# A change to a kernel

A Trainium2 kernel in raw Bass. Each change is traced through the code before it is run; then its result is given, and at the end why.

## The inputs

From the reference program:

~~~python
D_MODEL = 1024
BATCH = 1
SEQ = 2048
DEPTH = 1
C_CONV = 512
CONV_WIDTH = 31
N_HEADS = 8
HEAD_DIM = 64
H_IDX = 8
D_IDX = 64
TOPK_MAX = 256
Q_BLOCK = 128
D_FF = 2816
N_BRANCH = 2
RMS_EPS = 1e-6
LN_EPS = 1e-5
IN_SIZES = (2 * C_CONV, N_HEADS * HEAD_DIM, HEAD_DIM, HEAD_DIM, H_IDX * D_IDX, D_IDX, H_IDX, N_BRANCH * D_MODEL)
N_IN = 2 * C_CONV + N_HEADS * HEAD_DIM + 2 * HEAD_DIM + H_IDX * D_IDX + D_IDX + H_IDX + N_BRANCH * D_MODEL
kernel_name = "hybrid_conformer_conv_dsa_gated_block"
_drawn_inputs = setup_inputs
def setup_inputs(seed: int = 0) -> dict:
    key = jax.random.key(seed)
    ks = jax.random.split(key, 20)
    f32 = jnp.float32
    def nrm(k, shape, fan_in):
        return jax.random.normal(k, shape, f32) * (fan_in ** -0.5)
    def gain(k, shape):
        return 1.0 + 0.02 * jax.random.normal(k, shape, f32)
    return {
        "x": jax.random.normal(ks[0], (BATCH, SEQ, D_MODEL), f32),
        "norm_mix": gain(ks[1], (DEPTH, D_MODEL)),
        "w_in": nrm(ks[2], (DEPTH, D_MODEL, N_IN), D_MODEL),
        "b_gate": 0.02 * jax.random.normal(ks[3], (DEPTH, N_BRANCH * D_MODEL), f32),
        "conv_w": nrm(ks[4], (DEPTH, CONV_WIDTH, C_CONV), CONV_WIDTH),
        "conv_b": 0.02 * jax.random.normal(ks[5], (DEPTH, C_CONV), f32),
        "conv_ln_g": gain(ks[6], (DEPTH, C_CONV)),
        "conv_ln_b": 0.02 * jax.random.normal(ks[7], (DEPTH, C_CONV), f32),
        "w_conv_out": nrm(ks[8], (DEPTH, C_CONV, D_MODEL), C_CONV),
        "w_attn_out": nrm(ks[9], (DEPTH, N_HEADS * HEAD_DIM, D_MODEL), N_HEADS * HEAD_DIM),
        "w_out": nrm(ks[10], (DEPTH, D_MODEL, D_MODEL), D_MODEL),
        "norm_ffn": gain(ks[11], (DEPTH, D_MODEL)),
        "w_ffn_gate": nrm(ks[12], (DEPTH, D_MODEL, D_FF), D_MODEL),
        "w_ffn_up": nrm(ks[13], (DEPTH, D_MODEL, D_FF), D_MODEL),
        "w_ffn_down": nrm(ks[14], (DEPTH, D_FF, D_MODEL), D_FF),
        "norm_final": gain(ks[15], (D_MODEL,)),
    }
def setup_inputs(seed=0):
    import zlib
    import numpy as np
    out = dict(_drawn_inputs(seed))
    spreads = {}
    factors = {'b_gate': 8.0,
     'conv_b': 4.221,
     'conv_ln_g': 6.853,
     'conv_ln_b': 8.0,
     'norm_ffn': 4.074,
     'norm_final': 2.862}
    for name, (base, spread) in spreads.items():
        noise = np.random.default_rng([zlib.crc32(name.encode()), seed]).standard_normal(out[name].shape)
        drawn = base * np.exp(spread * noise) if base else spread * noise
        out[name] = __import__('jax').numpy.asarray(drawn.astype(out[name].dtype))
    for name, factor in factors.items():
        out[name] = (out[name] * factor).astype(out[name].dtype)
    return out
~~~

## The kernel

This version passes the check below. Parts that the changes do not touch are left out, as marked.

~~~python
import concourse.bass as bass
from concourse import mybir
from concourse.bass import ds
from contextlib import ExitStack
def build_block(nc, A):
    f32, f32r = mybir.dt.float32, mybir.dt.float32r
    i32 = mybir.dt.int32
    ALU, ACT, AX = mybir.AluOpType, mybir.ActivationFunctionType, mybir.AxisListType
    P = 128
    SEQ, D = A["x"].shape[1], A["x"].shape[2]
    CC = A["conv_b"].shape[1]
    TAPS = A["conv_w"].shape[1]
    DFF = A["w_ffn_gate"].shape[2]
    HEADS, DH, TOPK = 8, 64, 256
    RMS_EPS, LN_EPS = 1e-6, 1e-5
    ROWS = 512
    GROUPS = SEQ // ROWS
    RT = ROWS // P
# ... lines 19 to 47 left out
    BASE, TOTAL = {}, 0
# ... lines 49 to 63 left out
    def place_in(g, n):
        return KEYS_FIRST.index(n) if g == 0 else n
# ... lines 66 to 103 left out
    def units(b):
        n = (b + 1) * P
        return [(s, min(512, n - s)) for s in range(0, n, 512)]
    IDX_UNITS = [sum(HEADS * len(units(b)) for b in blocks(g) if picks(b)) for g in range(GROUPS)]
# ... lines 108 to 120 left out
    gb_dram = nc.dram_tensor("gate_b_scratch", (GROUPS, P, KD, ROWS), f32, kind="Internal").ap()
    ma_dram = nc.dram_tensor("conv_branch_scratch", (GROUPS, P, KD, ROWS), f32, kind="Internal").ap()
    x1_dram = nc.dram_tensor("x1_scratch", (GROUPS, P, RT, D), f32, kind="Internal").ap()
    kept_dram = nc.dram_tensor("split_weights_scratch", (KEPT, P, 2, 1024), f32, kind="Internal").ap()
    qs_dram = nc.dram_tensor("q_scratch", (GROUPS, P, HEADS, ROWS), f32, kind="Internal").ap()
    ctx = ExitStack()
    with ctx:
        def sb(name, shape, dt):
            return ctx.enter_context(nc.sbuf_tensor(name, shape, dt))
        def region(first, second):
            with nc.sbuf_tensor(*first) as a:
                pass
            return a, sb(*second)
        def sem(name):
            return ctx.enter_context(nc.semaphore(name))
        attn, HT = region(("attn", [P, 2 * KD * ROWS], f32), ("HT", [P, 2, KD, ROWS], f32r))
# ... lines 137 to 144 stand in the diff
        DIAG = YS[:, 0, 0:2 * P].rearrange("p (t n) -> p t n", t=2)
        M = QI[:, :, :].rearrange("p (m a) n -> p m (a n)", m=2)
        ATS = QI[:, :, :].rearrange("p (m a) n -> p m a n", m=2)
        KH = sb("KH", [P, SEQ], f32r)
        KL = sb("KL", [P, SEQ], f32r)
        IH = sb("IH", [P, SEQ], f32r)
        IL = sb("IL", [P, SEQ], f32r)
        VV = sb("VV", [P, SEQ // P, 2, DH], f32r)
        WS = sb("WS", [P, 2, 2, 1024], f32r)
        RAW, W3 = region(("RAW", [P, 2, 1024], f32), ("W3", [P, 2, 1024], f32r))
        TMP, PT = region(("TMP", [P, 4, 512], f32), ("PT", [P, 2, 2, 512], f32r))
        W_SIZE = KC * (ROWS + TAPS - 1) + KC * ROWS + KD * ROWS
# ... lines 157 to 159 left out
        GW = ROWS + TAPS - 1
        GLU = W[:, 0:KC * GW].rearrange("p (c n) -> p c n", c=KC)
        ACC = W[:, KC * GW:KC * GW + KC * ROWS].rearrange("p (c n) -> p c n", c=KC)
        SWISH = [WR[:, at:at + KC * ROWS].rearrange("p (c n) -> p c n", c=KC) for at in (0, KC * GW)]
        SGA = W[:, KC * GW + KC * ROWS:].rearrange("p (c n) -> p c n", c=KD)
        XF = W[:, KC * GW + KC * ROWS:].rearrange("p (t d) -> p t d", t=RT)
        SC = W[:, 0:RT * SEQ].rearrange("p (t n) -> p t n", t=RT)
# ... lines 167 to 176 stand in the diff
        vrow = W[0:44, VECTORS + CC:VECTORS + CC + P]
        vcol = sb("vcol", [P, 44], f32)
        cwrow = W[0:TAPS, VECTORS:VECTORS + CC]
        cw = sb("cw", [P, KC, 32], f32)
        wi = sb("wi", [P, RT, HEADS], f32)
        ssq = sb("ssq", [P, 4, 8], f32)
        m8 = sb("m8", [P, 8], f32)
        eps = sb("eps", [P, 1], f32)
        cand, flip = sb("cand", [P, RT], i32), sb("flip", [P, RT], i32)
        trial = sb("trial", [P, 32], i32)
        change, count, room = sb("change", [P, RT], i32), sb("count", [P, RT], f32), sb("room", [P, RT], f32)
        carry = sb("carry", [P, 1], f32)
        first_top = sb("first_top", [P, 2], f32)
        mx = sb("mx", [P, 4, 2], f32)
        den = sb("den", [P, 4, 2], f32)
        rs = sb("rs", [P, 2, 2], f32)
        PS = ctx.enter_context(nc.psum_tensor("PS", [P, 8, 512], f32))
        TAPSUM = PS[:, 4:8, :]
        V_MIX, V_FFN, V_BG, V_CB, V_LG, V_LB = 0, 8, 16, 32, 36, 40
        w_in_slot = [sem("w_arrived0"), sem("w_arrived1")]
        w_landed = [sem(f"split_landed{s}") for s in range(3)]
        w_kept = [sem("split_kept0"), sem("split_kept1")]
        w_hi, w_lo, w_used = sem("w_hi"), sem("w_lo"), sem("w_used")
        consts_in, consts_pool, vec_psum, vec_ready = sem("consts_in"), sem("consts_pool"), sem("vec_psum"), sem("vec_ready")
        dstep, gstep = sem("dve_step"), sem("pool_step")
        x_rows = [sem(f"x_row{t}") for t in range(RT)]
        x_in, ssq_done, rstd_done, sqrt_done = sem("x_in"), sem("ssq_done"), sem("rstd_done"), sem("sqrt_done")
        eps_ready, root_done, diag_ready = sem("eps_ready"), sem("root_done"), sem("scaled_identity_ready")
        factors_ready, third_scaled, fourth_scaled = sem("factors_ready"), sem("third_row_scaled"), sem("fourth_row_scaled")
        xn_ready, xt_psum, t_hi, t_ready = sem("xn_ready"), sem("xt_psum"), sem("t_hi"), sem("t_ready")
        sig_done, glu_done, conv_step = sem("sig_done"), sem("glu_done"), sem("conv_step")
        q_hi, q_free = sem("q_hi"), sem("q_free")
        kv_copied, kv_psum, v_hi, v_ready = sem("kv_copied"), sem("kv_psum"), sem("v_hi"), sem("v_ready")
        acc_ready, mean_psum, sq_done, var_psum, ln_sqrt, ln_ready = (sem("acc_ready"), sem("mean_psum"), sem("sq_done"),
                                                                      sem("var_psum"), sem("ln_sqrt"), sem("ln_ready"))
        xc_ready, sw_done, sw_hi, sw_ready = sem("xc_ready"), sem("sw_done"), sem("sw_hi"), sem("sw_ready")
        gate_free, gb_stage, gb_out, ma_done, ma_out = sem("gate_free"), sem("gb_stage"), [sem("gb_out0"), sem("gb_out1")], sem("ma_done"), [sem("ma_out0"), sem("ma_out1")]
        qs_out, qs_first, qs_in = sem("qs_out"), sem("qs_first_rows_in"), [sem(f"qs_in{t}") for t in range(RT)]
        idx_psum, idx_relu, idx_sum, wi_psum, wi_copied = sem("idx_psum"), sem("idx_relu"), sem("idx_sum"), sem("wi_psum"), sem("wi_copied")
        bit_step, topk_done, dist_ready = sem("bit_step"), sem("topk_done"), sem("dist_ready")
# ... lines 217 to 224 stand in the diff
        xr_in, wo_psum, x1_done, x1_out = sem("xr_in"), sem("wo_psum"), sem("x1_done"), sem("x1_out")
        x1_in, sg_done, up_done, h_prod, h_hi, h_ready = sem("x1_in"), sem("silu_done"), sem("up_copied"), sem("h_product"), sem("h_hi"), sem("h_ready")
        y_psum, y_copied, y_added, ny_done = sem("y_psum"), sem("y_copied"), sem("y_added"), sem("ny_done")
        gain_in, f_ssq, f_rstd, last_gained, f_gained, y_out = sem("gain_in"), sem("f_ssq"), sem("f_rstd"), sem("last_gained"), sem("f_gained"), sem("y_out")
        def norm_a(g):
# ... lines 230 to 234 left out
        def prob(g, i, e):
            held = ways(g)[0]
            n = 2 * SEQ // held
            at = (i % held * 2 + e) * n
            return probs[:, at:at + n]
        def half_tiles(n):
            return min(n, 2 * ((n + 3) // 4))
        def slots(g):
            out, at = [], {}
            for i in range(PAIRS):
                n = RT * g + i // (HEADS // 2) + 1
                mid = half_tiles(n)
                for half, (a, z) in enumerate(((0, mid), (mid, n))):
                    at[i, half] = range(len(out), len(out) + (z - a + 1) // 2)
                    out += [(i, k, min(2, z - k)) for k in range(a, z, 2)]
            return out, at
        PAIRS = RT * HEADS // 2
        def woven(g, i, e, lag, at):
            n = parts_of(g) if i < PAIRS else 0
            ks = at[i - lag, e] if i >= lag else range(0)
# ... lines 255 to 261 left out
        PART_BASE = [sum(2 * PAIRS * parts_of(a) for a in range(g)) for g in range(GROUPS)]
# ... lines 263 to 272 left out
        EXP_BASE = [sum((4 if halved(a) else 2) * PAIRS for a in range(g)) for g in range(GROUPS)]
# ... lines 274 to 287 left out
        def att_j(j):
            return att[:, j, 0:ROWS]
        block = ctx.enter_context(nc.Block())
        @block.sync
        def _(sp):
# ... lines 293 to 295 left out
            def load(c, slot, dst, src):
# ... lines 297 to 309 left out
                last = before(c, s)
                if last >= 0:
                    sp.wait_ge(w_used, last + 1)
# ... lines 313 to 316 left out
                if ph == "C" and c == BASE[ph, g] + 2:
                    sp.wait_ge(pt_used, pt_end(g, PAIRS - 1))
# ... lines 319 to 350 left out
            for ph, g in ORDER:
# ... lines 352 to 356 left out
                elif ph == "C":
                    if g > 0:
                        sp.wait_ge(qs_out, 16 * g)
                        for t in range(RT):
# ... lines 361 to 365 left out
                            sp.dma_start(QS[:, heads, cut:ROWS].bitcast(f32), qs_dram[g, :, heads, cut:ROWS]).then_inc(qs_in[t], 16)
# ... lines 367 to 380 left out
                else:
                    f0 = 0
                    for n in PARTS:
# ... lines 384 to 387 left out
                        if f0 + n == NF:
                            sp.wait_ge(w_used, c0 - 2 * n)
                            sp.dma_start(GAIN, A["norm_final"].rearrange("(a n) -> a n", a=1).to_broadcast([P, D])).then_inc(gain_in, 16)
# ... lines 391 to 404 left out
        def _(pool):
            steps = [0]
            def chained(ins):
                steps[0] += 1
                ins.then_inc(gstep, 1)
                pool.wait_ge(gstep, steps[0])
# ... lines 411 to 414 left out
                nc.gpsimd.tensor_tensor(out=WS[:, slot, 1, :], in0=RAW[:, slot, :], in1=WS[:, slot, 0, :].bitcast(f32),
                                        op=ALU.subtract).then_inc(w_lo, 1)
            def lo_run(c0, n):
                for j in range(n):
                    lo(c0 + j, j % 2)
            chained(nc.gpsimd.memset(ident[:, :], 0.0))
# ... lines 421 to 427 stand in the diff
            def distances(g):
                if g > 0:
                    pool.wait_ge(topk_done, g + 1)
                nc.gpsimd.iota(dist[:, :], pattern=[[1, 512]], base=0, channel_multiplier=-1,
                               allow_small_or_imprecise_dtypes=True).then_inc(dist_ready, 1)
            def finish_row(g, t, gain):
                if gain:
                    nc.gpsimd.tensor_tensor(out=NY[:, t, :], in0=NY[:, t, :], in1=GAIN, op=ALU.mult).then_inc(f_gained, 1)
                    return
# ... lines 437 to 450 stand in the diff
                    if t >= 2:
                        pool.wait_ge(s_masked, part(g, HEADS // 2 * (t - 1), 0, 0))
                    nc.gpsimd.tensor_tensor(out=M[:, t % 2, s:s + w], in0=sc, in1=dist[:, 0:w], op=ALU.add).then_inc(m_ready, 1)
            distances(0)
            h_done = 0
            y_done = 0
            for ph, g in ORDER:
                c0 = BASE[ph, g]
                if ph == "A":
                    lo_run(c0, LEN[ph])
# ... lines 461 to 475 stand in the diff
                        lo(c0 + 1, 1)
                        lo_run(c0 + 2, LEN[ph] - 2)
                    continue
                for n in PARTS:
                    base_h = h_done
                    def product(j):
# ... lines 482 to 484 left out
                        nc.gpsimd.tensor_tensor(out=TMP[:, s, :], in0=TMP[:, s, :], in1=TMP[:, 2 + s, :],
                                                op=ALU.mult).then_inc(h_prod, 1)
                    def h_lo(j):
                        pool.wait_ge(h_hi, base_h + j + 1)
                        nc.gpsimd.tensor_tensor(out=HT[:, 1, j, :], in0=TMP[:, j % 2, :], in1=HT[:, 0, j, :].bitcast(f32),
                                                op=ALU.subtract).then_inc(h_ready, 1)
                    def add_row(i):
# ... lines 492 to 494 left out
                        nc.gpsimd.tensor_tensor(out=xr, in0=xr, in1=YS[:, t, 512 * half:512 * half + 512],
                                                op=ALU.add).then_inc(y_added, 1)
# ... lines 497 to 530 left out
                chained(nc.gpsimd.tensor_scalar(ms, ssq[:, 3, 0:4], 1.0 / D, RMS_EPS, ALU.mult, ALU.add))
# ... lines 532 to 535 left out
                chained(nc.gpsimd.tensor_scalar(t, t, -0.5, 1.5, ALU.mult, ALU.add))
                nc.gpsimd.tensor_tensor(out=y, in0=y, in1=t, op=ALU.mult).then_inc(f_rstd, 1)
        @block.scalar
        def _(act):
            def hi(c, slot):
# ... lines 541 to 547 left out
                nc.scalar.activation(WS[:, slot, 0, :], RAW[:, slot, :], ACT.Copy).then_inc(w_hi, 1)
# ... lines 549 to 559 left out
            def square(n, src, t):
                if t >= 2:
                    act.wait_ge(ssq_done, RT * n + t - 1)
                nc.scalar.activation(TMP[:, 2 * (t % 2):2 * (t % 2) + 2, :].rearrange("p a n -> p (a n)"), src[:, t, :],
# ... lines 564 to 570 left out
            def scale_third(first, src, dst):
                act.wait_ge(factors_ready, first + 1)
                nc.scalar.activation(dst[:, 2, :], src[:, 2, :], ACT.Copy, scale=ssq[:, 2, 2:3]).then_inc(third_scaled, 1)
# ... lines 574 to 577 left out
            def scale_rows(n, src, dst):
# ... lines 579 to 581 left out
                for t in range(RT):
                    nc.scalar.activation(dst[:, t, :], src[:, t, :], ACT.Copy, scale=ssq[:, 2, t:t + 1]).then_inc(xn_ready, 1)
# ... lines 584 to 588 left out
            for ph, g in ORDER:
                c0 = BASE[ph, g]
                if ph == "A":
                    if g == 0:
# ... lines 593 to 599 left out
                        nc.scalar.activation(vcol[:, :], PS[:, 0, 0:44], ACT.Copy).then_inc(vec_ready, 1)
                        nc.scalar.activation(cw[:, :, 0:TAPS], PS[:, 1, 0:KC * 32].rearrange("p (c k) -> p c k", c=KC)[:, :, 0:TAPS],
                                             ACT.Copy).then_inc(vec_ready, 1)
# ... lines 603 to 624 left out
                    def kv_copies(j):
# ... lines 626 to 629 left out
                        for e in range(2):
                            nc.scalar.activation(dst[DH * e:DH * e + DH, ROWS * g:ROWS * g + ROWS], PS[0:DH, bank, :],
                                                 ACT.Copy).then_inc(q_hi, 1)
                        nc.scalar.activation(TMP[:, 2 + j, :], PS[:, bank, :], ACT.Copy,
                                             scale=1.0 if j == 0 else HEADS ** -0.5).then_inc(kv_copied, 1)
                        hi(c + 2, c % 2)
                    def index_relus():
                        nonlocal idx_done
                        start = idx_done
                        for b in blocks(g):
                            if not picks(b):
                                continue
                            for h in range(HEADS):
                                for s, w in units(b):
# ... lines 644 to 647 left out
                                    nc.scalar.activation(TMP[:, idx_done % 4, 0:w], PS[:, idx_bank(g, n), 0:w],
                                                         ACT.Relu, scale=DH ** -0.5).then_inc(idx_relu, 1)
# ... lines 650 to 661 left out
                    for c in range(KC):
                        at = c0 + place_in(g, 2 * c)
                        if g > 0 or c > 0:
                            used(at)
                            hi(at + 2, at % 2)
                        if KC * g + c >= 2:
                            act.wait_ge(glu_done, KC * g + c - 1)
                        nc.scalar.activation(TMP[:, c % 2, :], PS[:, conv_bank(g, 2 * c), :], ACT.Sigmoid).then_inc(sig_done, 1)
                        used(at + 1)
                        hi(at + 3, (at + 1) % 2)
# ... lines 672 to 679 left out
                    for d in range(KD):
# ... lines 681 to 686 left out
                        nc.scalar.activation(TMP[:, s, :], PS[:, (d + 2) % 4, :], ACT.Sigmoid,
# ... lines 688 to 690 left out
                        act.dma_start(gb_dram[g, :, d, :], TMP[:, s, :]).then_inc(gb_out[s], 16)
                    act.wait_ge(kv_psum, g + 1)
                    nc.scalar.activation(VV[:, RT * g:RT * g + RT, 0, :],
                                         PS[:, 2, :].rearrange("p (t d) -> p t d", t=RT)[:, :, DH:2 * DH], ACT.Copy).then_inc(v_hi, 1)
                    for d in range(KD):
# ... lines 696 to 700 left out
                        if d == LN_MEAN[g] - 1:
# ... lines 702 to 705 left out
                            for c in range(KC):
                                act.wait_ge(xc_ready, KC * g + c + 1)
                                nc.scalar.activation(TMP[:, c, :], ACC[:, c, :], ACT.Square).then_inc(sq_done, 1)
                        elif d == LN_VAR[g] - 1:
                            act.wait_ge(ln_sqrt, 2 * g + 1)
                            nc.scalar.activation(TMP[:, 1, :], TMP[:, 0, :], ACT.Sqrt).then_inc(ln_sqrt, 1)
                        elif d == KD - 2:
                            for c in range(KC):
# ... lines 714 to 717 left out
                                nc.scalar.activation(SWISH[0][:, c, :], ACC[:, c, :], ACT.Copy).then_inc(sw_hi, 1)
# ... lines 719 to 731 left out
                elif ph == "C":
                    table, at = slots(g)
                    held, lag = ways(g)
                    U = g + 1
                    def bc_copy(k):
                        if k < 0 or k != at[table[k][0], 1].stop - 1:
                            return
                        i = table[k][0]
                        n = PAIRS * g + i
                        act.wait_ge(pv_psum, n + 1)
# ... lines 742 to 748 stand in the diff
                        nc.scalar.activation(row, row, ACT.Exp, bias=mx[:, i % held, e:e + 1], scale=-1.0,
                                             accum_out=total).then_inc(exp_done, 1)
                    def second_half(i, e):
                        j = i if e else i - 1
                        if halved(g) and 0 <= j < PAIRS:
                            tiles = RT * g + j // (HEADS // 2) + 1
                            exponential(j, 1 - e, half_tiles(tiles), tiles)
                    for i in range(PAIRS + lag):
                        for e in range(2):
                            banks = at[i - lag, e] if i >= lag else range(0)
                            for u, k in enumerate(banks):
                                w = table[k][2] * 2 * P
                                act.wait_ge(pt_psum, PT_BASE[g] + k + 1)
                                if k >= 4:
                                    moved = place(k, len(table)) != k % 4
                                    act.wait_ge(pt_used, PT_BASE[g] + (len(table) - 3 if moved else k - 3))
                                nc.scalar.activation(pt_hl(g, k, len(table), 0, w), PS[:, 4 + k % 2, 0:w], ACT.Copy).then_inc(pt_hi, 1)
# ... lines 766 to 770 left out
                            if i < PAIRS:
                                tiles = RT * g + i // (HEADS // 2) + 1
                                act.wait_ge(s_masked, part(g, i, e, parts_of(g) - 1) + 1)
                                if e == 0 and i >= held:
                                    act.wait_ge(recip_done, PAIRS * g + i - held + 1)
                                exponential(i, e, 0, half_tiles(tiles) if halved(g) else tiles)
                    for k in range(len(table) - 3, len(table) - 1):
                        bc_copy(k)
                    for j in range(HEADS // 2):
                        if j == HEADS // 2 - 1:
                            bc_copy(len(table) - 1)
                        act.wait_ge(att_done, 2 * (PAIRS * (g + 1) - HEADS // 2 + j + 1))
                        nc.scalar.activation(ATS[:, 0, j, :], att_j(j), ACT.Copy).then_inc(at_hi, 1)
# ... lines 784 to 786 left out
                    for q in range(KC):
# ... lines 788 to 790 left out
                        for e in range(2):
                            d = 2 * q + e
                            act.wait_ge(mg_sum, KD * g + d + 1)
                            nc.scalar.activation(HT[:, 0, d, :], PS[:, d, :], ACT.Copy).then_inc(mg_hi, 1)
# ... lines 795 to 818 left out
                else:
# ... lines 820 to 835 left out
                    for p, n in enumerate(PARTS):
                        base_h = h_done
                        def h_hi_part(j):
                            act.wait_ge(h_prod, base_h + j + 1)
                            nc.scalar.activation(HT[:, 0, j, :], TMP[:, j % 2, :], ACT.Copy).then_inc(h_hi, 1)
                        last_part = c0 + 3 * n == BASE[ph, g] + LEN["F"]
                        for j in range(n):
# ... lines 843 to 848 left out
                            nc.scalar.activation(TMP[:, s, :], PS[:, pair_bank(g, p, j), :], ACT.Silu).then_inc(sg_done, 1)
# ... lines 850 to 855 left out
                            nc.scalar.activation(TMP[:, 2 + s, :], PS[:, pair_bank(g, p, j) + 1, :], ACT.Copy).then_inc(up_done, 1)
# ... lines 857 to 869 left out
                        if not last_part:
                            if y_done:
                                act.wait_ge(y_added, 2 * y_done)
                            for i, t in enumerate(range(RT - 1, -1, -1)):
# ... lines 874 to 878 left out
                                nc.scalar.activation(YS[:, t, :], PS[:, 2 * t:2 * t + 2, :].rearrange("p a n -> p (a n)"),
                                                     ACT.Copy).then_inc(y_copied, 1)
# ... lines 881 to 891 left out
        def _(dve):
            steps = [0]
            def chained(ins):
                steps[0] += 1
                ins.then_inc(dstep, 1)
                dve.wait_ge(dstep, steps[0])
            turns, marks = [0], [0]
            idx_done, conv_n = 0, 0
            def rstd_rows(n):
                dve.wait_ge(ssq_done, RT * (n + 1))
                ms, y, t = ssq[:, 1, 0:4], ssq[:, 2, 0:4], m8[:, 0:4]
                nc.vector.tensor_scalar(ms, ssq[:, 0, 0:4], 1.0 / D, RMS_EPS, ALU.mult, ALU.add).then_inc(sqrt_done, 1)
# ... lines 904 to 909 left out
            def factors(n, pair):
                first = 0 if n == 0 else 1
                at = slice(2 * pair, 2 * pair + 2)
# ... lines 913 to 915 left out
                dve.wait_ge(root_done, 2 * first + pair + 1)
# ... lines 917 to 921 left out
            def scaled_pairs(n, src, dst):
                first = 0 if n == 0 else 1
                chained(factors(n, 0))
                for r in range(2):
                    nc.vector.tensor_scalar(DIAG[:, r, :], ident[:, :], ssq[:, 2, r:r + 1], None, ALU.mult).then_inc(diag_ready, 1)
                factors(n, 1).then_inc(factors_ready, 1)
                dve.wait_ge(factors_ready, first + 1)
# ... lines 929 to 969 left out
            def first_mask(g):
# ... lines 971 to 974 left out
                for u, (s, w) in enumerate(units(b)):
# ... lines 976 to 981 left out
                    nc.vector.tensor_tensor(out=M[:, 0, s:s + w], in0=sc, in1=dist[:, 0:w],
                                            op=ALU.add).then_inc(m0_ready, 1)
            def tap(k, out):
                nonlocal conv_n
                for c in range(KC):
                    dve.wait_ge(conv_step, KC * conv_n - KC + c + 1)
                    nc.vector.scalar_tensor_tensor(out=out[:, c, :], in0=GLU[:, c, k:k + ROWS], scalar=cw[:, c, k:k + 1],
                                                   in1=TAPSUM[:, c, :], op0=ALU.mult, op1=ALU.add).then_inc(conv_step, 1)
                conv_n += 1
            def taps(k0, k1):
                nonlocal conv_n
                with dve.Fori(0, k1 - k0) as i:
                    for c in range(KC):
                        dve.wait_ge(conv_step, KC * conv_n - KC + c + 1 + KC * i)
                        nc.vector.scalar_tensor_tensor(out=TAPSUM[:, c, :], in0=GLU[:, c, ds(k0 + i, ROWS)],
                                                       scalar=cw[:, c, ds(k0 + i, 1)], in1=TAPSUM[:, c, :], op0=ALU.mult,
                                                       op1=ALU.add).then_inc(conv_step, 1)
# ... lines 999 to 1006 left out
            for ph, g in ORDER:
                c0 = BASE[ph, g]
                if ph == "A":
# ... lines 1010 to 1044 left out
                    def index_rows():
                        nonlocal idx_done
                        for t, b in enumerate(blocks(g)):
# ... lines 1048 to 1056 left out
                            for h in range(HEADS):
                                for u, (s, w) in enumerate(units(b)):
# ... lines 1059 to 1063 left out
                                    else:
                                        dve.wait_ge(idx_sum, idx_done - nu + 1)
                                        nc.vector.scalar_tensor_tensor(out=keys(g, t, s, w), in0=src, scalar=wi[:, t, h:h + 1],
                                                                       in1=keys(g, t, s, w), op0=ALU.mult,
                                                                       op1=ALU.add).then_inc(idx_sum, 1)
# ... lines 1069 to 1143 left out
                    def search_end():
                        count_rows(ALU.is_gt, chained)
                        nc.vector.tensor_scalar(room[:, :], count[:, :], -1.0, float(TOPK), ALU.mult, ALU.add).then_inc(topk_done, 1)
# ... lines 1147 to 1156 left out
                    if g == 0:
# ... lines 1158 to 1161 left out
                        nc.vector.tensor_copy(wi[:, :, :], PS[:, 1, :].rearrange("p (t d) -> p t d", t=RT)[:, :, DH:DH + HEADS]).then_inc(wi_copied, 1)
# ... lines 1163 to 1173 left out
                    nc.vector.tensor_copy(HIST[:, :, :], GLU[:, :, ROWS:GW])
                    for c in range(KC):
                        nc.vector.tensor_scalar(TAPSUM[:, c, :], GLU[:, c, 0:ROWS], cw[:, c, 0:1],
                                                vcol[:, V_CB + c:V_CB + c + 1], ALU.mult, ALU.add).then_inc(conv_step, 1)
# ... lines 1178 to 1195 left out
                    if g > 0:
                        nc.vector.tensor_copy(wi[:, :, :], PS[:, 3, :].rearrange("p (t d) -> p t d", t=RT)[:, :, DH:DH + HEADS])
                    nc.vector.tensor_tensor(out=VV[:, RT * g:RT * g + RT, 1, :],
                                            in0=PS[:, 2, :].rearrange("p (t d) -> p t d", t=RT)[:, :, DH:2 * DH],
# ... lines 1200 to 1213 left out
                    nc.vector.tensor_scalar(TMP[:, 0, :], PS[:, 3, :], LN_EPS, None, ALU.add).then_inc(ln_sqrt, 1)
                    dve.wait_ge(ln_sqrt, 2 * g + 2)
                    ms, y, t = TMP[:, 0, :], TMP[:, 1, :], TMP[:, 2, :]
# ... lines 1217 to 1219 left out
                    chained(nc.vector.tensor_scalar(t, t, -0.5, 1.5, ALU.mult, ALU.add))
# ... lines 1221 to 1249 left out
                    turns[0] += (BITS - 1) * TURNS
                    if split_counts(g):
                        raise_by_one()
                    search_end()
                elif ph == "C":
# ... lines 1255 to 1272 stand in the diff
                        step = 0
                        for e in range(2):
                            if i < PAIRS:
                                b, h = RT * g + i // (HEADS // 2), 2 * (i % (HEADS // 2)) + e
                                top = mx[:, i % held, e:e + 1]
                                if e == 0 and i >= held:
# ... lines 1279 to 1284 left out
                            for v, ks in woven(g, i, e, lag, at):
                                if v is not None:
                                    s, w = part_span(b, v)
                                    r = part(g, i, e, v)
                                    last = v + 1 == parts_of(g)
# ... lines 1290 to 1292 left out
                                    out = top if last else first_top[:, e:e + 1]
                                    nc.vector.tensor_tensor_reduce(out=prob(g, i, e)[:, s:s + w], in0=score_bank(r)[:, 0:w],
                                                                   in1=M[:, b % RT % 2, s:s + w].bitcast(f32), scale=-2.0 ** -(h + 1),
                                                                   scalar=low, op0=ALU.add, op1=ALU.min, accum_out=out).then_inc(s_masked, 1)
                                    low = out
                                for k in ks:
                                    w = table[k][2] * 2 * P
                                    dve.wait_ge(pt_hi, PT_BASE[g] + k + 1)
                                    nc.vector.tensor_tensor(out=pt_hl(g, k, len(table), 1, w), in0=PS[:, 4 + k % 2, 0:w],
                                                            in1=pt_hl(g, k, len(table), 0, w).bitcast(f32), op=ALU.subtract).then_inc(pt_ready, 1)
# ... lines 1303 to 1315 stand in the diff
                                                                        op=ALU.add))
                                        total = rs[:, n % 2, :]
                                    nc.vector.reciprocal(rs[:, n % 2, :], total).then_inc(recip_done, 1)
# ... lines 1319 to 1329 stand in the diff
                    dve.wait_ge(gm_in, 32 * (g + 1))
                    if g > 0:
                        dve.wait_ge(y_out, 16 * RT * g)
                    def merged_lo(d):
                        dve.wait_ge(mg_hi, KD * g + d + 1)
                        nc.vector.tensor_tensor(out=HT[:, 1, d, :], in0=PS[:, d, :], in1=HT[:, 0, d, :].bitcast(f32),
                                                op=ALU.subtract).then_inc(mg_ready, 1)
                    for d in range(KD):
# ... lines 1338 to 1342 left out
                        nc.vector.tensor_tensor(out=PS[:, d, :], in0=PS[:, d, :], in1=MA[:, d, :], op=ALU.add).then_inc(mg_sum, 1)
# ... lines 1344 to 1349 left out
                    for t in range(RT):
# ... lines 1351 to 1354 left out
                        nc.vector.tensor_tensor(out=XR[:, t, :], in0=PS[:, 2 * t:2 * t + 2, :].rearrange("p a n -> p (a n)"),
                                                in1=XR[:, t, :], op=ALU.add).then_inc(x1_done, 1)
# ... lines 1357 to 1359 left out
                else:
# ... lines 1361 to 1363 left out
                    for t in range(RT):
# ... lines 1365 to 1368 left out
                        nc.vector.tensor_tensor(out=NY[:, t, :], in0=PS[:, 2 * t:2 * t + 2, :].rearrange("p a n -> p (a n)"),
                                                in1=XR[:, t, :], op=ALU.add).then_inc(ny_done, 1)
# ... lines 1371 to 1377 left out
        def _(pe):
            mm = nc.tensor.matmul
            def transposed(n, src, k, bank):
                pe.wait_ge(xn_ready, RT * n)
                for t in range(RT):
                    ins = nc.tensor.transpose(PS[:, bank, t * P:(t + 1) * P], src[:, t, k * P:(k + 1) * P], ident[:, :])
                ins.then_inc(xt_psum, 1)
            def vectors():
                pe.wait_ge(consts_in, 16 * 7)
                nc.tensor.transpose(PS[:, 0, 0:44], vrow[:, :], ident[0:44, 0:44])
                for c in range(KC):
                    ins = nc.tensor.transpose(PS[:, 1, 32 * c:32 * c + TAPS], cwrow[:, c * P:(c + 1) * P], ident[0:TAPS, 0:TAPS])
                ins.then_inc(vec_psum, 1)
            def transposed_pairs(n, src, dst):
                first = 0 if n == 0 else 1
                for k in [*range(2, KD), 0, 1]:
# ... lines 1394 to 1396 left out
                    for t in range(2):
                        pe.wait_ge(diag_ready, 2 * first + t + 1)
                        mm(PS[:, k, t * P:(t + 1) * P], src[:, t, k * P:(k + 1) * P], DIAG[:, t, :], start=True, stop=True)
                pe.wait_ge(third_scaled, first + 1)
                pe.wait_ge(fourth_scaled, first + 1)
                for k in range(KD):
                    for t in range(2, RT):
                        ins = nc.tensor.transpose(PS[:, k, t * P:(t + 1) * P], dst[:, t, k * P:(k + 1) * P], ident[:, :])
# ... lines 1405 to 1410 left out
            def col_chunk(c, bank, src, ready=None, ready_at=0):
                arrived(c)
                for k in range(KD):
# ... lines 1414 to 1416 left out
                    mm(PS[:, bank, :], wh, src[:, 0, k, :], start=k == 0, stop=False)
# ... lines 1418 to 1427 left out
            def half_chunk(c, banks, src, ready=None, ready_at=0):
                arrived(c)
                for e in range(2):
                    for k in range(KC):
                        if ready is not None:
                            pe.wait_ge(ready, ready_at + k + 1)
                        at = slice(k * 2 * P + e * P, k * 2 * P + (e + 1) * P)
# ... lines 1435 to 1471 left out
            for ph, g in ORDER:
                c0 = BASE[ph, g]
                if ph == "A":
# ... lines 1475 to 1481 left out
                    def index_scores():
                        nonlocal idx_done
                        start = idx_done
                        for t, b in enumerate(blocks(g)):
                            if not picks(b):
                                continue
                            for h in range(HEADS):
                                for s, w in units(b):
# ... lines 1490 to 1501 left out
                                    mm(o, lhs, IL[:, s:s + w], start=False, stop=True).then_inc(idx_psum, 1)
                                    idx_done += 1
                                    if g > 0:
                                        first = BASE["F", g - 1]
# ... lines 1506 to 1563 left out
                    for j in range(1 if g == 0 else 2):
                        for t in range(RT):
                            ins = nc.tensor.transpose(PS[:, 2 + j, t * P:(t + 1) * P], TMP[:, 2 + j, t * P:(t + 1) * P], ident[:, :])
                    ins.then_inc(kv_psum, 1)
                    for d in range(KD):
# ... lines 1569 to 1572 left out
                        if d == LN_MEAN[g]:
                            pe.wait_ge(acc_ready, g + 1)
                            for c in range(KC):
                                ins = mm(PS[:, 2, :], meanm[:, :], ACC[:, c, :], start=c == 0, stop=c == KC - 1)
                            ins.then_inc(mean_psum, 1)
                        elif d == LN_VAR[g]:
                            for c in range(KC):
                                pe.wait_ge(sq_done, KC * g + c + 1)
                                ins = mm(PS[:, 3, :], meanm[:, :], TMP[:, c, :], start=c == 0, stop=c == KC - 1)
# ... lines 1582 to 1595 left out
                elif ph == "C":
                    if g == 0:
                        pe.wait_ge(idx_relu, IDX_UNITS[0])
                    table, at = slots(g)
                    held, lag = ways(g)
                    U = g + 1
                    def transposes(k):
                        i, k0, tiles = table[k]
                        if g > 0 and k == 0:
                            pe.wait_ge(ny_done, RT * g)
                        pe.wait_ge(exp_done, exps_to(g, i, 3 if k0 + tiles <= half_tiles(RT * g + i // (HEADS // 2) + 1) else 4))
                        if PT_BASE[g] + k >= 2:
                            pe.wait_ge(pt_ready, PT_BASE[g] + k - 1)
                        for a in range(tiles):
                            for e in range(2):
                                ins = nc.tensor.transpose(PS[:, 4 + k % 2, (2 * a + e) * P:(2 * a + e + 1) * P],
                                                          prob(g, i, e)[:, (k0 + a) * P:(k0 + a + 1) * P], ident[:, :])
                        ins.then_inc(pt_psum, 1)
                    def values(k):
                        if k < 0:
                            return
# ... lines 1617 to 1623 stand in the diff
                        for a in range(tiles):
                            v = VV[:, k0 + a, :, :].rearrange("p s d -> p (s d)")
                            p_hi, p_lo = (pt_hl(g, k, len(table), part, 4 * P)[:, a * 2 * P:(a + 1) * 2 * P] for part in range(2))
                            mm(o, v, p_hi, start=k0 + a == 0, stop=False)
# ... lines 1628 to 1640 stand in the diff
                                t, h = i // (HEADS // 2), 2 * (i % (HEADS // 2)) + e
                                if g > 0 and t == 0 and e == 0:
                                    pe.wait_ge(qs_in[h // 2] if h else qs_first, 16 * g)
                                elif g > 0 and t == 1 and h == 0:
                                    pe.wait_ge(qs_in[0], 16 * g)
                                lhs = QS[:, h, t * P:(t + 1) * P]
                            for v, ks in woven(g, i, e, lag, at):
                                if v is not None:
# ... lines 1649 to 1654 left out
                                    for at_s in range(0, w0, 512):
                                        s, w = s0 + at_s, min(512, w0 - at_s)
                                        o = score_bank(r)[:, at_s:at_s + w]
                                        mm(o, lhs, KH[:, s:s + w], start=True, stop=False)
                                        ins = mm(o, lhs, KL[:, s:s + w], start=False, stop=True)
# ... lines 1660 to 1663 left out
                    for k in range(len(table) - 2, len(table)):
                        values(k)
                    for q in range(KC):
                        half_chunk(c0 + q, [2 * q, 2 * q + 1], lambda part, k: ATS[:, part, k, :],
                                   at_ready if q == 0 else None, HEADS // 2 * g)
# ... lines 1669 to 1718 left out
~~~

## The check

Each version is built for the chip and then run in the instruction-level simulator with its race detector on. The run must end, and the outputs must be finite and agree with the reference within bounds. A version can fail by a data race, a semaphore race, a deadlock, NaN or inf, wrong values, a read of memory that it has not written, or a refusal by the build. The simulator fills memory that was never written with NaN and refuses most reads of bytes that still belong to an earlier tile.

## Change 1, to the kernel above

~~~diff
--- before.py
+++ after.py
@@ -137,8 +137,7 @@
         GAIN = attn[:, 6 * ROWS:8 * ROWS]
         NY = attn[:, KD * ROWS:2 * KD * ROWS].rearrange("p (t d) -> p t d", t=RT)
         att = attn[:, 0:4 * ROWS].rearrange("p (j n) -> p j n", j=4)
-        bcs = attn[:, 4 * ROWS + 2 * P:4 * ROWS + 4 * P].rearrange("p (s n) -> p s n", s=2)
-        pvl = attn[0:DH, 5 * ROWS:6 * ROWS].rearrange("p (s n) -> p s n", s=2)
+        rsb = attn[:, 4 * ROWS:4 * ROWS + 2 * P].rearrange("p (s n) -> p s n", s=2)
         probs, HF = region(("probs", [P, 4 * SEQ], f32), ("HF", [P, 2, KD, ROWS], f32r))
         XR, QS = region(("XR", [P, RT, D], f32), ("QS", [P, HEADS, ROWS], f32r))
         YS, QI = region(("YS", [P, RT, D], f32), ("QI", [P, HEADS, ROWS], f32r))
@@ -167,10 +166,10 @@
         SC0 = probs[:, 0:RT * 2 * ROWS].rearrange("p (t n) -> p t n", t=RT)[:, :, ROWS:2 * ROWS]
         GB = W[:, 0:KD * ROWS].rearrange("p (c n) -> p c n", c=KD)
         MA = W[:, KD * ROWS:2 * KD * ROWS].rearrange("p (c n) -> p c n", c=KD)
+        pvb, pvl = TMP[:, 0:2, 0:3 * P], TMP[0:DH, 2:4, 0:2 * P]
         HIST = sb("HIST", [P, KC, TAPS - 1], f32)
         ident = sb("ident", [P, P], f32)
         meanm = sb("meanm", [P, P], f32)
-        ones = sb("ones", [P, DH], f32)
         upper = sb("upper", [P, P], f32)
         flags, ties = region(("flags", [P, SEQ], mybir.dt.uint8), ("ties", [P, 2, 512], mybir.dt.float16))
         dist = sb("dist", [P, 512], mybir.dt.float16)
@@ -217,8 +216,7 @@
         trial_ready, act_counted = sem("trial_ready"), sem("rows_counted_by_act")
         mark_step, marked0, marked, m0_ready, m_ready, s_psum, s_masked, exp_done = sem("mark_step"), sem("first_keys_marked"), sem("keys_marked"), sem("first_mask_ready"), sem("mask_ready"), sem("s_psum"), sem("scores_masked"), sem("exp_done")
         pt_psum, pt_hi, pt_ready, pt_used = sem("pt_psum"), sem("pt_hi"), sem("pt_ready"), sem("pt_used")
-        recip_done, pv_psum, bc_done, att_done = sem("recip_done"), sem("pv_psum"), sem("bc_copied"), sem("att_done")
-        att_summed = sem("att_summed")
+        rsb_ready, recip_done, pv_psum, bc_done, att_done = sem("rsb_ready"), sem("recip_done"), sem("pv_psum"), sem("bc_copied"), sem("att_done")
         at_hi, at_ready = sem("at_hi"), sem("at_ready")
         first_half_psum = sem("first_half_of_chunk_in_psum")
         gm_in, mg_sum, mg_hi, mg_ready = sem("gates_in"), sem("merged_sum"), sem("merged_hi"), sem("merged_ready")
@@ -421,7 +419,6 @@
             chained(nc.gpsimd.affine_select(out=ident[:, :], in_=ident[:, :], compare_op=ALU.not_equal, fill=1.0, base=0,
                                             pattern=[[-1, P]], channel_multiplier=1))
             nc.gpsimd.memset(meanm[:, :], 1.0 / CC)
-            nc.gpsimd.memset(ones[:, :], 1.0)
             chained(nc.gpsimd.memset(upper[:, :], 0.0))
             nc.gpsimd.affine_select(out=upper[:, :], in_=upper[:, :], compare_op=ALU.is_ge, fill=MASKED, base=0,
                                     pattern=[[-1, P]], channel_multiplier=1).then_inc(consts_pool, 1)
@@ -437,14 +434,26 @@
                 pool.wait_ge(f_rstd, g + 1)
                 pool.wait_ge(gain_in, 16 * (g + 1))
                 chained(nc.gpsimd.tensor_scalar(NY[:, t, :], NY[:, t, :], ssq[:, 1, 4 + t:5 + t], None, ALU.mult))
+            def spread_sums(g, i):
+                n = PAIRS * g + i
+                pool.wait_ge(recip_done, n + 1)
+                if n >= 2:
+                    pool.wait_ge(pv_psum, n - 1)
+                nc.gpsimd.tensor_copy(rsb[:, n % 2, :].rearrange("p (f d) -> p f d", f=2),
+                                      rs[:, n % 2, :].rearrange("p (f o) -> p f o", o=1).to_broadcast([P, 2, DH])).then_inc(rsb_ready, 1)
             def weigh(g, i):
                 n = PAIRS * g + i
                 t, j = i // (HEADS // 2), i % (HEADS // 2)
                 out = att[:, j, t * P:(t + 1) * P]
-                pool.wait_ge(att_summed, n + 1)
-                nc.gpsimd.tensor_tensor(out=out, in0=out, in1=bcs[:, n % 2, :], op=ALU.mult).then_inc(att_done, 2)
-            def masks(g, t):
-                for s, w in units(RT * g + t):
+                pool.wait_ge(bc_done, n + 1)
+                for e in range(2):
+                    ins = nc.gpsimd.tensor_tensor(out=att[DH * e:DH * e + DH, j, t * P:(t + 1) * P],
+                                                  in0=pvb[0:DH, n % 2, e * P:(e + 1) * P],
+                                                  in1=pvl[:, n % 2, e * P:(e + 1) * P], op=ALU.add)
+                chained(ins)
+                nc.gpsimd.tensor_tensor(out=out, in0=out, in1=pvb[:, n % 2, 2 * P:3 * P], op=ALU.mult).then_inc(att_done, 2)
+            def masks(g, t, first, last):
+                for s, w in units(RT * g + t)[first:last]:
                     pool.wait_ge(marked, MASK_BASE[g] + (t - 1) * (g + 1) + s // 512 + 1)
                     sc = keys(g, t, s, w)
                     chained(nc.gpsimd.tensor_scalar(sc, sc, -BIG, float(s - (RT * g + t) * P), ALU.mult, ALU.add))
@@ -461,15 +470,20 @@
                     continue
                 if ph == "C":
                     pool.wait_ge(dist_ready, g + 1)
-                    for i in range(PAIRS):
-                        if i in (0, 3, 7):
-                            masks(g, (0, 3, 7).index(i) + 1)
-                        if g == 0 and i == PAIRS - 2:
+                    masks(g, 1, 0, RT)
+                    for i in range(PAIRS + 1):
+                        if i < PAIRS:
+                            spread_sums(g, i)
+                        if g == 0 and i == PAIRS - 1:
                             pool.wait_ge(pt_used, pt_end(g, PAIRS - 1) - 3)
                             lo(c0, 0)
-                        weigh(g, i)
-                        if g > 0 and 4 <= i < 4 + 2 * RT:
-                            finish_row(g - 1, (i - 4) // 2, i % 2)
+                        if i > 0:
+                            weigh(g, i - 1)
+                        for t in (2, 3):
+                            if i in (4 * t - 5, 4 * t - 4):
+                                masks(g, t, *((0, 2) if i == 4 * t - 5 else (2, RT)))
+                        if g > 0 and 5 <= i < 5 + 2 * RT:
+                            finish_row(g - 1, (i - 5) // 2, (i - 5) % 2)
                     if g == 0:
                         pool.wait_ge(pt_used, pt_end(g, PAIRS - 1))
                         pool.wait_ge(at_ready, HEADS // 2)
@@ -742,7 +756,7 @@
                         if n >= 2:
                             act.wait_ge(att_done, 2 * (n - 1))
                         nc.scalar.activation(pvl[:, n % 2, :], PS[DH:P, 6 + n % 2, 0:2 * P], ACT.Copy)
-                        nc.scalar.activation(bcs[:, n % 2, :], PS[:, 6 + n % 2, 2 * P:3 * P], ACT.Copy).then_inc(bc_done, 1)
+                        nc.scalar.activation(pvb[:, n % 2, :], PS[:, 6 + n % 2, 0:3 * P], ACT.Copy).then_inc(bc_done, 1)
                     def exponential(i, e, k0, k1):
                         row = prob(g, i, e)[:, k0 * P:k1 * P]
                         total = den[:, i % held + (held if k0 else 0), e:e + 1]
@@ -1255,18 +1269,6 @@
                     table, at = slots(g)
                     held, lag = ways(g)
                     U = g + 1
-                    def weigh(k):
-                        if k < 0 or k != at[table[k][0], 1].stop - 1:
-                            return
-                        i = table[k][0]
-                        n = PAIRS * g + i
-                        t, j = i // (HEADS // 2), i % (HEADS // 2)
-                        dve.wait_ge(bc_done, n + 1)
-                        for e in range(2):
-                            ins = nc.vector.tensor_tensor(out=att[DH * e:DH * e + DH, j, t * P:(t + 1) * P],
-                                                          in0=PS[0:DH, 6 + n % 2, e * P:(e + 1) * P],
-                                                          in1=pvl[:, n % 2, e * P:(e + 1) * P], op=ALU.add)
-                        ins.then_inc(att_summed, 1)
                     for i in range(PAIRS + lag):
                         t, u_mark = i // (HEADS // 2) + 1, i % (HEADS // 2)
                         marking = t < RT and u_mark < U and not marks_ahead(g)
@@ -1303,13 +1305,12 @@
                                     if marking and step < MARKS:
                                         mark(t, RT * g + t, u_mark, step)
                                         step += 1
-                                    weigh(k - 3)
                             if i >= lag:
                                 if e == 0:
                                     n = PAIRS * g + i - lag
                                     dve.wait_ge(exp_done, exps_to(g, i - lag, 4))
                                     if n >= 2:
-                                        dve.wait_ge(pv_psum, n - 1)
+                                        dve.wait_ge(rsb_ready, n - 1)
                                     total = den[:, (i - lag) % held, :]
                                     if halved(g):
                                         chained(nc.vector.tensor_tensor(out=rs[:, n % 2, :], in0=total, in1=den[:, (i - lag) % held + held, :],
@@ -1319,11 +1320,7 @@
                         while marking and step < MARKS:
                             mark(t, RT * g + t, u_mark, step)
                             step += 1
-                    for k in range(len(table) - 3, len(table) - 1):
-                        weigh(k)
                     for j in range(HEADS // 2):
-                        if j == HEADS // 2 - 1:
-                            weigh(len(table) - 1)
                         dve.wait_ge(at_hi, HEADS // 2 * g + j + 1)
                         nc.vector.tensor_tensor(out=ATS[:, 1, j, :], in0=att_j(j), in1=ATS[:, 0, j, :].bitcast(f32),
                                                 op=ALU.subtract).then_inc(at_ready, 1)
@@ -1617,7 +1614,7 @@
                         i, k0, tiles = table[k]
                         n = PAIRS * g + i
                         if k0 == 0 and n >= 2:
-                            pe.wait_ge(att_summed, n - 1)
+                            pe.wait_ge(bc_done, n - 1)
                         pe.wait_ge(pt_ready, PT_BASE[g] + k + 1)
                         o = PS[:, 6 + n % 2, 0:2 * P]
                         end = RT * g + i // (HEADS // 2)
@@ -1628,13 +1625,8 @@
                             ins = mm(o, v, p_lo, start=False, stop=k0 + a == end)
                         ins.then_inc(pt_used, 1)
                         if k0 + tiles == end + 1:
-                            pe.wait_ge(recip_done, n + 1)
-                            if n >= 2:
-                                pe.wait_ge(bc_done, n - 1)
-                            for e in range(2):
-                                ins = mm(PS[DH * e:DH * e + DH, 6 + n % 2, 2 * P:3 * P], rs[:, n % 2, e:e + 1].to_broadcast([P, DH]),
-                                         ident[:, :], start=True, stop=True)
-                            ins.then_inc(pv_psum, 1)
+                            pe.wait_ge(rsb_ready, n + 1)
+                            mm(PS[:, 6 + n % 2, 2 * P:3 * P], rsb[:, n % 2, :], ident[:, :], start=True, stop=True).then_inc(pv_psum, 1)
                     for i in range(PAIRS + lag):
                         for e in range(2):
                             if i < PAIRS:
~~~

### Trace

1. The hunks in order.
- Views: `bcs` (attn 2304..2560) and the old `pvl` (attn 2560..3072) go. `rsb` takes attn 2048..2304. `pvb` becomes `TMP[:, 0:2, 0:3 * P]` and `pvl` becomes `TMP[0:DH, 2:4, 0:2 * P]`.
- `ones` and its memset go.
- Semaphores: `att_summed` goes and `rsb_ready` comes.
- Pool: `spread_sums` is new, `weigh` does both the add and the multiply, `masks` takes a unit range, and the phase C loop has PAIRS + 1 trips.
- ACT: `bc_copy` copies 384 columns of bank 6 + n % 2 into `pvb`.
- DVE: `weigh` is removed, and the reciprocal waits on `rsb_ready`.
- PE: `values` waits on `bc_done`, and one matmul uses `rsb` in place of two with a broadcast.

2. New operands. `spread_sums` reads `rs[:, n % 2, :]` ([P,2]) broadcast to [P,2,64] and writes 128 columns of `rsb`, all in SBUF, so the PSUM ban on GpSimd is respected. Its `weigh` reads only `pvb`, `pvl` and `att`, also SBUF. The matmul gives `out[m, n] = rsb[n, m]`: rows 0..63 carry the factors of head e=0 and rows 64..127 those of e=1. That is the previous layout, so the values are right. `ones` has no printed reader.

3. Handshake on `rs` and `rsb`. At n=0 DVE increments `recip_done` to 1, pool spreads and `rsb_ready` becomes 1, then PE waits `rsb_ready` 1 and increments `pv_psum` to 1. At n=2 DVE waits `rsb_ready` 1, so spread 0 has read `rs[:, 0]`; pool waits `pv_psum` 1, so the matmul has read `rsb[:, 0]`. At n=15 the waits are `rsb_ready` 14 and `pv_psum` 14. Could `rs` or `rsb` be overwritten early? `dve.wait_ge(rsb_ready, n - 1)` and `pool.wait_ge(pv_psum, n - 1)` rule that out.

4. Banks 6 and 7. PE fills bank 6 at n=0 and ACT reads it after `pv_psum`. The copy into `pvb` carries the `bc_done` increment; the `pvl` copy is earlier on the same engine, whose queue is strict FIFO. PE at n=2 waits `bc_done` 1. DVE no longer reads the bank, so the dropped `att_summed` wait has no reader left to protect. PE's removed `recip_done` wait is implied through `rsb_ready`, and its removed `bc_done` wait is replaced by the one at k0 == 0.

5. Reuse of `pvb` and `pvl` against pool: ACT at n=2 waits `att_done` 2, posted by weigh 0, which chains its two adds before the multiply. Among these two users alone the slots are safe.

6. Who else owns those TMP bytes in phase C? The declaration is `TMP, PT = region(("TMP", [P, 4, 512], f32), ("PT", [P, 2, 2, 512], f32r))`. `region` closes the first tensor before opening the second, so both have the same address and both hold 2048 words. `PT[:, s, part, :]` is row 2s + part of TMP. Thus `pvb[:, 0]` is the first 384 words of PT slot 0's high part, `pvb[:, 1]` those of slot 0's low part, and `pvl` lies on slot 1's two parts.

7. Does `pt_hl` use PT? Its body is left out. The printed lines give it four places: `place(k, len(table)) != k % 4` and the reuse wait of k - 3. Each place needs a high and a low part of 512 words, the shape of one PT slot, so PT gives two. The other two fit W3/RAW ([P,2,1024]): SP holds chunk BASE + 2 back on `pt_used` up to `pt_end(g, PAIRS - 1)`, while WS may already be receiving the first chunks for g > 0. For g > 0, YS/QI holds `M`, W holds the scores, probs is full (held * 2 * 2 * SEQ / held = 4 * SEQ), and XR/QS holds queries. With c0 and c0 + 1 in WS, no printed buffer other than PT offers the remaining two places there. This is an inference from declarations, though a strong one.

8. Run it with PT live. ACT writes transposed group k's high part into its place (`pt_hi`), DVE writes the low part (`pt_ready`), and PE reads both in `values(k)`. `bc_copy(k)` acts only when k is the last group of pair n. It waits `pv_psum` n + 1 and `att_done` 2(n - 1). The first says `values` has finished pair n's groups. Groups k+1 and k+2 of pair n+1 may already be in their places, because the transposes run ahead: `transposes` waits only `pt_ready` for k - 1, and the tail calls `values(k)` for the last two groups separately. With four rotating places, some of them are in PT.

9. First overlap. Pair 0 of g=0 has one tile, so the table has one group in its first half and none in its second (`half_tiles(1)` = min(1, 2) = 1). Then `at[0, 1].stop - 1` is 0 and pair 0 is group 0; pairs 1, 2 and 3 are groups 1, 2 and 3. bc_copy for n=0 fills rows 0 and 2 of TMP, and n=1 fills rows 1 and 3. Those four rows are the two parts of both PT slots, so whichever places map there are hit. Does any wait order DVE's low-part write or PE's reads of PT against the ACT copies? `att_done` and `pv_psum` concern earlier pairs only. In the other direction, pool reads `pvb` during `weigh(g, i - 1)` while ACT writes a new group after `pt_used` k - 3; this wait does not cover those reads. DVE's `pt_ready` write waits `pt_hi`, not `att_done`. Nothing closes either direction.

10. The old views sat in attn 2304..3072, below `GAIN` at 3072 and `NY` at 4096 and above `att`, so they were clear of PT. The new placement loses that.

11. `rsb` in attn. It overlays `HT[:, 0, 4, 0:256]`. The feed-forward matmuls of g - 1 read it earlier on PE. The first spread waits `recip_done`, which follows `exp_done` and scores issued after those matmuls; matmuls complete in program order. The merged write to HT[:, 0, 4] follows attention's end. No fault there.

12. Pool order and deadlock. `masks(g, 1, 0, RT)` now stands before every spread, and DVE's third reciprocal waits for the first spread. If lag were 1 and U = 4, the fourth mark of row 1 would fall in the DVE trip holding that reciprocal, and a cycle could form. `ways`, `MARKS` and `marks_ahead` are left out, so this stays undecided. For row 2, masks at i=3 and i=4 come after spreads 3 and 4, enough for DVE to reach trips 5 and 7 at lag 1.

13. Ranking. The overlap of `pvb`/`pvl` with PT needs no unusual timing, and it has unordered pairs in several directions: ACT write against PE read, DVE write against pool read. The detector should report it in phase C of the first group where PT places are live, ahead of any comparison of values. A mask cycle is the weaker possibility. The forecast is a data race.

Verdict before the run: it fails with a data race (chance of passing: 21 in 100).

### Result

The version failed with a data race.

~~~text
RaceCondition: Single-core race (core 0)
WRITE(TMP) without proper synchronization with prior op READ(PT) which is PE instruction #1031, but this WRITE is only synchronized with PE instructions through #1030.
Prior Instruction I-13892 :  PE Matmult wait:S[pt_ready]>=2 out=[dt.float32@PS_set+3584:[[4096, 128], [1, 256]]] in=[dt.float32r@PT_set+1024:[[2048, 128], [1, 256]], dt.float32r@VV_set:[[2048, 128], [1, 128]]] start_tensor_calc=True stop_tensor_calc=False tile_size=(128, 128) tile_position=(0, 0) 
Current Instruction I-3247 : ACT Activation wait:S[pv_psum]>=1 out=[dt.float32@TMP_set+1024:[[2048, 64], [1, 256]]] in=[dt.float32@PS_set+265216:[[4096, 64], [1, 256]], 0, 1, 0] func=ActivationFunctionType.Copy 
~~~

## Trying a fix

Step 9 found it: the ACT `pvl` copy for pair 0 (`pv_psum` 1, TMP+1024) hits PT+1024, which PE #1031 reads for group 1; ACT covers only #1030. Both views must leave PT; attn 2304..3072 holds them once each head's halves share its own 64 partitions.

~~~diff
--- before.py
+++ after.py
@@ -167,5 +167,5 @@
         GB = W[:, 0:KD * ROWS].rearrange("p (c n) -> p c n", c=KD)
         MA = W[:, KD * ROWS:2 * KD * ROWS].rearrange("p (c n) -> p c n", c=KD)
-        pvb, pvl = TMP[:, 0:2, 0:3 * P], TMP[0:DH, 2:4, 0:2 * P]
+        pvb = attn[:, 4 * ROWS + 2 * P:6 * ROWS].rearrange("p (s n) -> p s n", s=2)
         HIST = sb("HIST", [P, KC, TAPS - 1], f32)
         ident = sb("ident", [P, P], f32)
@@ -447,9 +447,5 @@
                 out = att[:, j, t * P:(t + 1) * P]
                 pool.wait_ge(bc_done, n + 1)
-                for e in range(2):
-                    ins = nc.gpsimd.tensor_tensor(out=att[DH * e:DH * e + DH, j, t * P:(t + 1) * P],
-                                                  in0=pvb[0:DH, n % 2, e * P:(e + 1) * P],
-                                                  in1=pvl[:, n % 2, e * P:(e + 1) * P], op=ALU.add)
-                chained(ins)
+                chained(nc.gpsimd.tensor_tensor(out=out, in0=pvb[:, n % 2, 0:P], in1=pvb[:, n % 2, P:2 * P], op=ALU.add))
                 nc.gpsimd.tensor_tensor(out=out, in0=out, in1=pvb[:, n % 2, 2 * P:3 * P], op=ALU.mult).then_inc(att_done, 2)
             def masks(g, t, first, last):
@@ -756,6 +752,9 @@
                         if n >= 2:
                             act.wait_ge(att_done, 2 * (n - 1))
-                        nc.scalar.activation(pvl[:, n % 2, :], PS[DH:P, 6 + n % 2, 0:2 * P], ACT.Copy)
-                        nc.scalar.activation(pvb[:, n % 2, :], PS[:, 6 + n % 2, 0:3 * P], ACT.Copy).then_inc(bc_done, 1)
+                        for e in range(2):
+                            for part in range(2):
+                                nc.scalar.activation(pvb[DH * e:DH * e + DH, n % 2, part * P:(part + 1) * P],
+                                                     PS[DH * part:DH * part + DH, 6 + n % 2, e * P:(e + 1) * P], ACT.Copy)
+                        nc.scalar.activation(pvb[:, n % 2, 2 * P:3 * P], PS[:, 6 + n % 2, 2 * P:3 * P], ACT.Copy).then_inc(bc_done, 1)
                     def exponential(i, e, k0, k1):
                         row = prob(g, i, e)[:, k0 * P:k1 * P]
~~~

Two slots of 384 words fill attn 2304..3072 exactly, between `rsb` and `GAIN`, so no PT byte is shared. The last of five ACT copies carries `bc_done`, and `att_done` still guards slot reuse. The layout gives pool the same sums. The main risk is the deadlock of step 12, which the race may have hidden: all masks of row 1 stand before the first spread. It depends on left-out lines, so passing is only moderately likely. Chance of passing: 62 in 100.

The patched version passed the check.

The run confirms that `pvb` outside PT ends the race; the patched version was not run on a chip. It cures the fault and adds no wait. Both slots and the early release of the PSUM bank stay; ACT now issues five copies for a pair where the change had two. The run also ended with the masks of row 1 still before the first spread, so the feared deadlock did not occur.

## Why change 1 failed

The rule that decides: two accesses to shared bytes, of which at least one writes, need an order between them, whichever names they use. `pv_psum` at n + 1 covers the value matmuls of the pairs through n, while the groups of the next pair may already be in PT and still be unread. Before the change `bcs` and the old `pvl` lay in attn, which shares no byte with PT. The Trainium skill's architecture page says engines run in parallel and meet through semaphores, so the race stands on a chip.

The trace in hindsight. The forecast was right, by the right cause. Steps 6, 8 and 9 decided it. Step 7 placed PT behind `pt_hl` by inference from a left-out body; the message confirms a PT read by a value matmul.

Step 8 is false where it says that `transposes` waits only `pt_ready`: it also waits `exp_done`, and `ny_done` at the first group when g > 0. The race does not turn on this.

Step 12 left a mask cycle open. The patch leaves `masks(g, 1, 0, RT)` where the change put it, and the patched version ends, so that cycle does not occur here.

To carry over. When a change moves a scratch view into bytes that also have another name, as `region` gives them, list what the other tensor holds in that phase. Check that every write under one name is ordered, directly or through a chain of waits, against the reads and writes under the other, in both directions and including groups running ahead.
